# Declaring the final indirect row scatters into the output independent of one another

A Trainium2 kernel in Tile, reviewed for correctness before it was run.

## The reference

~~~python
import jax, jax.numpy as jnp
from jax import lax
import numpy as np
D_MODEL = 1024
BATCH = 1
SEQ = 1024
DEPTH = 1
D_CONV = D_MODEL // 2
D_POOL = D_MODEL // 2
D_SC = D_MODEL // 2
CONV_A_K = 31
SC_K = 3
POOL_WINDOWS = (2, 4, 8, 16)
N_POOL_GROUPS = len(POOL_WINDOWS)
POOL_GROUP_DIM = D_POOL // N_POOL_GROUPS
POOL_OUT_DIM = D_MODEL // N_POOL_GROUPS
MAX_WINDOW = max(POOL_WINDOWS)
N_BRANCH = 3
PROJ_SPLITS = (D_CONV, 2 * D_CONV, 2 * D_CONV + D_POOL, 2 * D_CONV + D_POOL + D_SC,
               2 * D_CONV + D_POOL + 2 * D_SC, 2 * D_CONV + D_POOL + 3 * D_SC)
D_IN_PROJ = 2 * D_CONV + D_POOL + 3 * D_SC + N_BRANCH * D_MODEL
N_MEM = 256
XATTN_HEADS = 4
XATTN_HEAD_DIM = D_MODEL // XATTN_HEADS
MOE_GROUPS = 4
EXPERTS_PER_GROUP = 4
N_EXPERTS = MOE_GROUPS * EXPERTS_PER_GROUP
EXPERT_TOP_K = 2
D_EXPERT = D_MODEL // 4
EPS = 1e-6
kernel_name = "hybrid_gated_conv_pool_shortconv_hiermoe"
def rmsnorm(x, g):
    xf = x.astype(jnp.float32)
    y = xf * lax.rsqrt(jnp.mean(xf * xf, axis=-1, keepdims=True) + EPS)
    return (y * g.astype(jnp.float32)).astype(x.dtype)
def layernorm(x, g, b):
    xf = x.astype(jnp.float32)
    mu = jnp.mean(xf, axis=-1, keepdims=True)
    var = jnp.mean(jnp.square(xf - mu), axis=-1, keepdims=True)
    y = (xf - mu) * lax.rsqrt(var + EPS)
    return (y * g.astype(jnp.float32) + b.astype(jnp.float32)).astype(x.dtype)
def causal_dwconv(u, w):
    k = w.shape[0]
    u_pad = jnp.pad(u, ((0, 0), (k - 1, 0), (0, 0)))
    return lax.conv_general_dilated(
        u_pad, w[:, None, :].astype(u.dtype), window_strides=(1,), padding='VALID',
        dimension_numbers=('NWC', 'WIO', 'NWC'), feature_group_count=u.shape[-1])
def multiscale_pool_minus_token(u):
    s = u.shape[1]
    uf = u.astype(jnp.float32)
    cs = jnp.cumsum(uf, axis=1)
    cs_pad = jnp.pad(cs, ((0, 0), (MAX_WINDOW, 0), (0, 0)))
    t = jnp.arange(s, dtype=jnp.int32)
    outs = []
    for i, w in enumerate(POOL_WINDOWS):
        c0, c1 = i * POOL_GROUP_DIM, (i + 1) * POOL_GROUP_DIM
        prev = cs_pad[:, MAX_WINDOW - w:MAX_WINDOW - w + s, c0:c1]
        cnt = jnp.minimum(t + 1, w).astype(jnp.float32)[None, :, None]
        outs.append((cs[:, :, c0:c1] - prev) / cnt - uf[:, :, c0:c1])
    return jnp.concatenate(outs, axis=-1).astype(u.dtype)
def gated_branch_mixer(h, w_in, conv_a_w, conv_a_b, ln_a_g, ln_a_b, w_a_out,
                       w_pool_grp, pool_scale, conv_c_w, w_c_out, w_o):
    bsz, s, _ = h.shape
    proj = h @ w_in
    a_val, a_gate, u_pool, c_x, c_b, c_c, g = jnp.split(proj, PROJ_SPLITS, axis=-1)
    a = a_val * jax.nn.sigmoid(a_gate)
    a = causal_dwconv(a, conv_a_w) + conv_a_b
    a = jax.nn.silu(layernorm(a, ln_a_g, ln_a_b)) @ w_a_out
    p = multiscale_pool_minus_token(u_pool).reshape(bsz, s, N_POOL_GROUPS, POOL_GROUP_DIM)
    p = jnp.einsum('bsgc,gco->bsgo', p, w_pool_grp).reshape(bsz, s, D_MODEL) * pool_scale
    c = (c_b * causal_dwconv(c_c * c_x, conv_c_w)) @ w_c_out
    gates = jax.nn.sigmoid(g).reshape(bsz, s, N_BRANCH, D_MODEL)
    merged = gates[:, :, 0] * a + gates[:, :, 1] * p + gates[:, :, 2] * c
    return merged @ w_o
def memory_cross_attention(h, mem_n, w_xq, w_xkv, w_xo):
    bsz, s, _ = h.shape
    q = (h @ w_xq).reshape(bsz, s, XATTN_HEADS, XATTN_HEAD_DIM)
    k, v = jnp.split(mem_n @ w_xkv, 2, axis=-1)
    k = k.reshape(bsz, N_MEM, XATTN_HEADS, XATTN_HEAD_DIM)
    v = v.reshape(bsz, N_MEM, XATTN_HEADS, XATTN_HEAD_DIM)
    scores = jnp.einsum('bshd,bmhd->bhsm', q, k).astype(jnp.float32) * (XATTN_HEAD_DIM ** -0.5)
    probs = jax.nn.softmax(scores, axis=-1).astype(v.dtype)
    o = jnp.einsum('bhsm,bmhd->bshd', probs, v).reshape(bsz, s, D_MODEL)
    return o @ w_xo
def hierarchical_moe(h, w_rg, b_rg, w_re, b_re, w_e_gate, w_e_up, w_e_down):
    bsz, s, d = h.shape
    t = h.reshape(-1, d)
    n = t.shape[0]
    p_grp = jax.nn.softmax((t @ w_rg + b_rg).astype(jnp.float32), axis=-1)
    g_val, g_idx = lax.top_k(p_grp, 1)
    le = (t @ w_re + b_re).astype(jnp.float32).reshape(n, MOE_GROUPS, EXPERTS_PER_GROUP)
    le_sel = jnp.take_along_axis(le, g_idx[:, :, None], axis=1)[:, 0]
    p_exp = jax.nn.softmax(le_sel, axis=-1)
    e_val, e_idx = lax.top_k(p_exp, EXPERT_TOP_K)
    e_val = e_val / jnp.sum(e_val, axis=-1, keepdims=True)
    weight = g_val * e_val
    eid = g_idx * EXPERTS_PER_GROUP + e_idx
    gate = jnp.sum(jax.nn.one_hot(eid, N_EXPERTS, dtype=jnp.float32) * weight[..., None], axis=1)
    act = jax.nn.silu(jnp.einsum('nd,edf->nef', t, w_e_gate)) * jnp.einsum('nd,edf->nef', t, w_e_up)
    act = act * gate[:, :, None].astype(act.dtype)
    out = jnp.einsum('nef,efd->nd', act, w_e_down)
    return out.reshape(bsz, s, d)
def setup_inputs(seed: int = 0) -> dict:
    key = jax.random.key(seed)
    ks = jax.random.split(key, 32)
    f32 = jnp.float32
    def nrm(k, shape, scale):
        return jax.random.normal(k, shape, f32) * scale
    def gain(k, shape):
        return 1.0 + 0.02 * jax.random.normal(k, shape, f32)
    L = DEPTH
    return {
        "x": nrm(ks[0], (BATCH, SEQ, D_MODEL), 1.0),
        "mem": nrm(ks[1], (BATCH, N_MEM, D_MODEL), 1.0),
        "norm_mix_g": gain(ks[2], (L, D_MODEL)),
        "w_in": nrm(ks[3], (L, D_MODEL, D_IN_PROJ), D_MODEL ** -0.5),
        "conv_a_w": nrm(ks[4], (L, CONV_A_K, D_CONV), CONV_A_K ** -0.5),
        "conv_a_b": nrm(ks[5], (L, D_CONV), 0.02),
        "ln_a_g": gain(ks[6], (L, D_CONV)),
        "ln_a_b": nrm(ks[7], (L, D_CONV), 0.02),
        "w_a_out": nrm(ks[8], (L, D_CONV, D_MODEL), D_CONV ** -0.5),
        "w_pool_grp": nrm(ks[9], (L, N_POOL_GROUPS, POOL_GROUP_DIM, POOL_OUT_DIM), POOL_GROUP_DIM ** -0.5),
        "pool_scale": gain(ks[10], (L, D_MODEL)),
        "conv_c_w": nrm(ks[11], (L, SC_K, D_SC), SC_K ** -0.5),
        "w_c_out": nrm(ks[12], (L, D_SC, D_MODEL), D_SC ** -0.5),
        "w_o": nrm(ks[13], (L, D_MODEL, D_MODEL), D_MODEL ** -0.5),
        "norm_x_g": gain(ks[14], (L, D_MODEL)),
        "norm_mem_g": gain(ks[15], (L, D_MODEL)),
        "w_xq": nrm(ks[16], (L, D_MODEL, D_MODEL), D_MODEL ** -0.5),
        "w_xkv": nrm(ks[17], (L, D_MODEL, 2 * D_MODEL), D_MODEL ** -0.5),
        "w_xo": nrm(ks[18], (L, D_MODEL, D_MODEL), D_MODEL ** -0.5),
        "norm_ffn_g": gain(ks[19], (L, D_MODEL)),
        "w_rg": nrm(ks[20], (L, D_MODEL, MOE_GROUPS), D_MODEL ** -0.5),
        "b_rg": nrm(ks[21], (L, MOE_GROUPS), 0.01),
        "w_re": nrm(ks[22], (L, D_MODEL, N_EXPERTS), D_MODEL ** -0.5),
        "b_re": nrm(ks[23], (L, N_EXPERTS), 0.01),
        "w_e_gate": nrm(ks[24], (L, N_EXPERTS, D_MODEL, D_EXPERT), D_MODEL ** -0.5),
        "w_e_up": nrm(ks[25], (L, N_EXPERTS, D_MODEL, D_EXPERT), D_MODEL ** -0.5),
        "w_e_down": nrm(ks[26], (L, N_EXPERTS, D_EXPERT, D_MODEL), D_EXPERT ** -0.5),
        "norm_f_g": gain(ks[27], (D_MODEL,)),
    }
def reference(x, mem, norm_mix_g, w_in, conv_a_w, conv_a_b, ln_a_g, ln_a_b, w_a_out,
              w_pool_grp, pool_scale, conv_c_w, w_c_out, w_o, norm_x_g, norm_mem_g,
              w_xq, w_xkv, w_xo, norm_ffn_g, w_rg, b_rg, w_re, b_re,
              w_e_gate, w_e_up, w_e_down, norm_f_g):
    for l in range(DEPTH):
        h = rmsnorm(x, norm_mix_g[l])
        x = x + gated_branch_mixer(h, w_in[l], conv_a_w[l], conv_a_b[l], ln_a_g[l], ln_a_b[l],
                                   w_a_out[l], w_pool_grp[l], pool_scale[l], conv_c_w[l],
                                   w_c_out[l], w_o[l])
        x = x + memory_cross_attention(rmsnorm(x, norm_x_g[l]), rmsnorm(mem, norm_mem_g[l]),
                                       w_xq[l], w_xkv[l], w_xo[l])
        x = x + hierarchical_moe(rmsnorm(x, norm_ffn_g[l]), w_rg[l], b_rg[l], w_re[l], b_re[l],
                                 w_e_gate[l], w_e_up[l], w_e_down[l])
    return rmsnorm(x, norm_f_g)
_drawn_inputs = setup_inputs
def setup_inputs(seed=0):
    import zlib
    import numpy as np
    out = dict(_drawn_inputs(seed))
    spreads = {}
    factors = {'conv_a_b': 2.671,
     'ln_a_g': 3.425,
     'ln_a_b': 3.757,
     'pool_scale': 4.154,
     'norm_x_g': 5.939,
     'norm_mem_g': 4.805,
     'b_rg': 64.0,
     'b_re': 64.0,
     'norm_f_g': 9.689,
     'norm_ffn_g': 8.0}
    for name, (base, spread) in spreads.items():
        noise = np.random.default_rng([zlib.crc32(name.encode()), seed]).standard_normal(out[name].shape)
        drawn = base * np.exp(spread * noise) if base else spread * noise
        out[name] = __import__('jax').numpy.asarray(drawn.astype(out[name].dtype))
    for name, factor in factors.items():
        out[name] = (out[name] * factor).astype(out[name].dtype)
    return out
~~~

## The kernel before

This version passed the check below.

Parts that the change does not touch are left out, as marked.

~~~python
from contextlib import ExitStack
import concourse.bass as bass
import concourse.tile as tile
from concourse import mybir
from concourse.bass import ds
from concourse.masks import make_identity
from concourse._compat import with_exitstack
F32 = mybir.dt.float32
F32R = mybir.dt.float32r
BF16 = mybir.dt.bfloat16
I32 = mybir.dt.int32
AF = mybir.ActivationFunctionType
OP = mybir.AluOpType
AX = mybir.AxisListType
PSUM = bass.MemoryType.PSUM
DRAM = bass.MemoryType.DRAM
P = 128
H = P // 2
D = 1024
S = 1024
KD = D // P
NT = S // P
NMEM = 256
NH = 4
NE = 16
TAPS = 31
PADA = TAPS - 1
PADP = 16
EPS = 1e-6
BIG = 1e30
NBLK = S // P
ORDER = [0, 4, 8, 12, 1, 5, 9, 13, 2, 6, 10, 14, 3, 7, 11, 15]
NF = 13
NB_MORE = NF * (NBLK - 2) + (NE - NF) * NBLK
CW = {}
# ... lines 36 to 40 left out
NCOL = _off
# ... lines 42 to 54 left out
class Stream:
# ... lines 56 to 67 left out
    def load_to(self, n):
        n = min(n, len(self.items))
        while self.n_dma < n:
# ... lines 71 to 73 left out
            if isinstance(r, tuple):
                pool, tag, nb = r
                r = pool.tile([P, D], F32, tag=tag, bufs=nb, name=f"raw{i}")
# ... lines 77 to 80 left out
    def split_to(self, n):
# ... lines 82 to 84 left out
        while self.n_split < n:
            i = self.n_split
            pool, th, tl, nb = self.rings_of(i)
            hi = pool.tile([P, D], F32R, tag=th, bufs=nb, name=f"wh{i}")
            lo = pool.tile([P, D], F32R, tag=tl, bufs=nb, name=f"wl{i}")
# ... lines 90 to 110 left out
def kernel_body(ctx: ExitStack, tc: tile.TileContext, x, mem, rows, cols, w_in, w_ac,
# ... lines 112 to 115 left out
    dram = ctx.enter_context(tc.tile_pool(name="dram", bufs=1, space=DRAM))
    kv_d = dram.tile([4, P, D], F32, name="kv_d")
    x1_d = dram.tile([S, D], F32, name="x1_d")
    t_d = dram.tile([S + P, D], F32, name="t_d")
    x2_d = dram.tile([S + P, D], F32, name="x2_d")
    blk_d = dram.tile([NB_MORE * P + P, 2], I32, name="blk_d")
    row_d = dram.tile([NB_MORE * P, 6], I32, name="row_d")
    const = ctx.enter_context(tc.tile_pool(name="const", bufs=1))
    psums = ctx.enter_context(ExitStack())
    acc = psums.enter_context(tc.tile_pool(name="acc", bufs=3, space=PSUM))
    sm = psums.enter_context(tc.tile_pool(name="sm", bufs=2, space=PSUM))
    small = ctx.enter_context(tc.tile_pool(name="small", bufs=2))
    minus_half = small.tile([P, 2 * NT], F32, tag="mh", bufs=1, name="minus_half")
    def acc_tile(name):
        t = acc.tile([P, D], F32, tag="acc", name=name)
        return t
    def halves(ap):
        return [ap[:, 0:512], ap[:, 512:1024]]
    ident = const.tile([P, P], F32, name="ident")
    colt = const.tile([P, NCOL + 1], F32, name="colt")
    onesm = const.tile([P, P], F32, name="onesm")
# ... lines 137 to 141 left out
    def rstd_of(ss, name, n=1, y=None, base=EPS):
        pool = small if y is None else mo
        v = pool.tile([P, NT], F32, tag="v", bufs=2, name=f"v_{name}")[:, :n]
        if y is None:
            y = pool.tile([P, NT], F32, tag="y", bufs=2, name=f"y_{name}")[:, :n]
# ... lines 147 to 149 left out
    def sumsq(src, junk, name):
        ss = small.tile([P, 1], F32, tag="ss", name=f"ss_{name}")
        act.activation(junk, src, AF.Square, accum_out=ss)
        return ss
    def transposes(src, name, n=8):
# ... lines 155 to 157 left out
        return ps
    def split_into(dst, src):
        act.copy(dst.hi, src)
        dve.tensor_tensor(dst.lo, src, dst.hi.bitcast(F32), op=OP.subtract)
    def chan_of(j):
        return merged[:, :, j * P:(j + 1) * P]
    def k8(ap):
        return ap.rearrange("p (k c) -> p k c", k=8)
    mix = ExitStack()
    hpool = mix.enter_context(tc.tile_pool(name="hpool", bufs=1, reuse_waits="tile"))
    hT = Split(hpool.tile([P, KD, S], F32R, name="hTh"), hpool.tile([P, KD, S], F32R, name="hTl"))
    wpool = mix.enter_context(tc.tile_pool(name="wpool", bufs=3, reuse_waits="tile"))
    pre = ExitStack()
    pp = pre.enter_context(tc.tile_pool(name="pp", bufs=1, reuse_waits="tile"))
    memT = Split(pp.tile([P, KD, NMEM], F32R, name="memTh"), pp.tile([P, KD, NMEM], F32R, name="memTl"))
    g_mix = pp.tile([P, D], F32, name="g_mix")
    xr = {}
    def load_rows(key, src, queue):
        t = pp.tile([P, D], F32, tag="xr", bufs=5, name=f"xr_{key}")
# ... lines 177 to 196 left out
    junk = pp.tile([P, D], F32, name="junk")
# ... lines 198 to 200 left out
    def prep_square(key, b, i, n):
        if i == 0:
            sums[b] = small.tile([P, n], F32, tag="ssb", name=f"ssb{b}")
# ... lines 204 to 206 left out
    def prep_scale(key, b, i, g):
        xn = pp.tile([P, D], F32, tag="xn", bufs=2, name=f"xn_{key}")
        dve.scalar_tensor_tensor(xn, xr[key], rstds[b][:, i:i + 1], g, op0=OP.mult, op1=OP.mult)
        xn_of[key] = xn
    def prep_tr(key):
        xn_of[key] = transposes(xn_of[key], key)
    def prep_ev(key, dst):
        split_into(dst, k8(xn_of.pop(key)))
    mps = [acc_tile(f"tr_m{h}") for h in range(2)]
    for i in range(2):
# ... lines 217 to 233 left out
    st.load_to(7)
    nc.sync.dma_start(g_mix, rows[0:1, :].to_broadcast([P, D]))
    prep_rstd("m", 2)
    rbm = pp.tile([P, NMEM], F32, name="rbm")
    diag = pp.tile([P, 2, P], F32, name="diag")
    for i in range(2):
        dve.tensor_scalar(diag[:, i, :], ident, rstds["m"][:, i:i + 1], None, op0=OP.mult)
    def mem_scale():
        ps = sm.tile([P, 512], F32, tag="sm", name="rbm_ps")
# ... lines 243 to 246 left out
    def at(step, f):
        xplan.setdefault(step, []).append(f)
    sq_at, rstd_at, sc_at = [0, 0, 1, 1, 4, 5, 6, 7], [1, 7], [3, 4, 5, 6, 9, 10, 11, 12]
    for t in range(NT):
# ... lines 251 to 265 left out
    W_ITEM = {}
    def add_item(key, ap):
        W_ITEM[key] = len(mst_items)
        mst_items.append((ap, None))
    def add_in(ct):
        add_item(("in", ct), w_in[ct])
    T_AV, T_AG, T_U, T_CX, T_CB, T_CC, T_GA, T_GP, T_GC = 0, 4, 8, 12, 16, 20, 24, 32, 40
# ... lines 273 to 296 left out
    for c in range(16):
# ... lines 298 to 320 left out
        if c % 4 == 3:
            ev = pp.tile([P, D], F32, tag="ev", bufs=2, name=f"kvev{c}")
# ... lines 323 to 330 left out
    mg_pool = ctx.enter_context(tc.tile_pool(name="mg", bufs=1, side="right", reuse_waits="tile"))
    merged = mg_pool.tile([P, NT, D], F32, name="merged")
    apool = ExitStack()
    ap_ = apool.enter_context(tc.tile_pool(name="convp", bufs=1, side="right", reuse_waits="tile"))
    mp = mix.enter_context(tc.tile_pool(name="mp", bufs=1, reuse_waits="tile"))
    def tmp_tile(name, w=D):
        t = mp.tile([P, D + PADP], F32, tag="tmp", bufs=4, name=name)
# ... lines 338 to 345 left out
    conv = [ap_.tile([P, S], F32, name=f"conv{i}") for i in range(4)]
    def queue_conv(i, glu):
        def tap0():
            dve.tensor_scalar(conv[i], glu[:, 0:S], col("conv_w", i * TAPS), col("conv_b", i),
                              op0=OP.mult, op1=OP.add)
        fillers.append(tap0)
        for k in range(1, TAPS):
            fillers.append(lambda k=k: dve.scalar_tensor_tensor(
                conv[i], glu[:, k:k + S], col("conv_w", i * TAPS + k), conv[i], op0=OP.mult, op1=OP.add))
    steps = []
    def proj(key, ev, nfill):
        def mm():
# ... lines 358 to 368 left out
            return ps
        steps.append((W_ITEM[key], mm, ev, nfill))
    sig = {}
    def ev_sig(key):
# ... lines 373 to 377 left out
    def stage_a(i):
        proj(("in", T_AG + i), ev_sig(("a", i)), 5)
        def ev(ps):
            glu = ap_.tile([P, PADA + S], F32, tag="glu", bufs=2, name=f"glu{i}")
# ... lines 382 to 385 left out
    def stage_p(g):
        w = 2 << g
        bh = mp.tile([P, S], F32R, tag="bh", bufs=4, name=f"ph{g}")
        bl = mp.tile([P, S], F32R, tag="bl", bufs=4, name=f"pl{g}")
# ... lines 390 to 412 left out
        for q in range(2):
# ... lines 414 to 419 left out
            def ev(ps, j=j):
                dve.scalar_tensor_tensor(chan_of(j), k8(ps), col("pool_s", j), k8(sig.pop(("p", j))),
                                         op0=OP.mult, op1=OP.mult)
            steps.append((W_ITEM[("pool", g)], mm, ev, 0))
    cbr = []
    def stage_c1(i):
# ... lines 426 to 439 left out
        def ev_b(ps):
            c = loc["c"]
            dve.tensor_tensor(c, ps, c, op=OP.mult)
            b = Split(mp.tile([P, S], F32R, tag="bh", bufs=4, name=f"cbh{i}"),
                      mp.tile([P, S], F32R, tag="bl", bufs=4, name=f"cbl{i}"))
            split_into(b, c)
            cbr.append(b)
        proj(("in", T_CX + i), ev_x, 6)
        proj(("in", T_CC + i), ev_c, 3)
        proj(("in", T_CB + i), ev_b, 5)
    def stage_out(br, tg, j, bvec):
# ... lines 451 to 458 left out
        def mm_halves():
            w = mst.get(W_ITEM[("out", br, j // 2)])
            pss = []
            for c0 in (0, 512):
                ps = sm.tile([P, 512], F32, tag="sm", name=f"pso{br}_{j}_{c0}")
                for k in range(4):
                    w0 = ((j % 2) * 4 + k) * P
                    mm3(nc, [ps], w[:, w0:w0 + P], [bvec[k][:, c0:c0 + 512]], k == 0, k == 3)
                pss.append(ps)
            return pss
        def ev_halves(pss):
# ... lines 470 to 475 left out
        if tg == T_GA and j == 7:
            steps.append((W_ITEM[("out", br, j // 2)], mm_halves, ev_halves, 0))
            return
        def ev(ps):
            s = sig.pop((br, j))
            dve.tensor_tensor(s, ps, s, op=OP.mult)
            dve.tensor_tensor(chan_of(j), chan_of(j), k8(s), op=OP.add)
        steps.append((W_ITEM[("out", br, j // 2)], mm, ev, 1))
    sbr = []
    def ln_queue():
        loc = {}
        def sum4(dst, srcs):
            dve.tensor_tensor(dst, srcs[0], srcs[1], op=OP.add)
            return [lambda s=s: dve.tensor_tensor(dst, dst, s, op=OP.add) for s in srcs[2:]]
        def f_sum():
            loc["t"] = tmp_tile("lnsum")
# ... lines 492 to 494 left out
        def f_red(h, name):
            ps = sm.tile([P, 512], F32, tag="sm", name=f"{name}{h}")
# ... lines 497 to 528 left out
        def f_silu():
            for i in range(4):
                act.activation(conv[i], conv[i], AF.Silu, scale=col("ln_g", i), bias=col("ln_b", i))
        fillers.append(f_sum)
        fillers.append(lambda: f_add(2))
        fillers.append(lambda: f_add(3))
        for h in range(2):
            fillers.append(lambda h=h: f_red(h, "mean"))
        for i in range(4):
            for h in range(2):
                fillers.append(lambda i=i, h=h: f_cen(i, h))
        for i in range(4):
            fillers.append(lambda i=i: f_sq(i))
        for h in range(2):
            fillers.append(lambda h=h: f_red(h, "var"))
        fillers.append(lambda: (f_rstd(0), f_rstd(1)))
        for h in range(2):
            fillers.append(lambda h=h: f_newton(h))
        for i in range(4):
            fillers.append(lambda i=i: f_z(i))
        fillers.append(f_silu)
    for g in range(4):
        stage_a(g)
# ... lines 552 to 561 left out
    def split_s():
        fill(len(fillers))
        for i in range(4):
            b = Split(mp.tile([P, S], F32R, tag="bh", bufs=4, name=f"sh{i}"),
                      mp.tile([P, S], F32R, tag="bl", bufs=4, name=f"sl{i}"))
            split_into(b, conv[i])
            sbr.append(b)
    a_items = [(w_o[k], None) for k in range(KD)] + [(kv_d[k], None) for k in range(2)] \
        + [(w_q[k], None) for k in range(KD)] + [(kv_d[2 + k], None) for k in range(2)] \
        + [(w_xo[k], None) for k in range(KD)] + [(w_e[e, q], None) for e in range(NE) for q in range(6)]
    for n, (wi, mm, ev, nf) in enumerate(steps):
# ... lines 573 to 575 left out
        if n == s_at:
            split_s()
            apool.close()
            w0p = ctx.enter_context(tc.tile_pool(name="w0p", bufs=1, side="right", reuse_waits="tile"))
# ... lines 580 to 582 left out
        if n == 2:
            for dst in (t_d, x2_d, out):
                nc.sync.dma_start(dst[S:S + P, :], zeros)
        ahead = max(s[0] for s in steps[:n + 3])
        mst.load_to(ahead + 2)
# ... lines 588 to 592 left out
    rp = ctx.enter_context(tc.tile_pool(name="rp", bufs=1, reuse_waits="tile"))
    att = ExitStack()
    xpool = att.enter_context(tc.tile_pool(name="xpool", bufs=1, reuse_waits="tile"))
    sml = att.enter_context(tc.tile_pool(name="sml", bufs=2, reuse_waits="tile"))
    atp = att.enter_context(tc.tile_pool(name="atp", bufs=1, reuse_waits="tile"))
    pool_e.memset(atp.tile([P, 64], F32, name="shift"), 0.0)
    ringp = ctx.enter_context(tc.tile_pool(name="ringp", bufs=1, side="right", reuse_waits="tile"))
    NB = 9
    ring_a = (w0p, "wh3", "wl3", 3)
    ring_b = (ringp, "wh9", "wl9", NB)
    I_KT, I_WQ, I_VT, I_XO, EW = 8, 10, 18, 20, 28
# ... lines 604 to 627 left out
    def ring_tile(i, name):
        pool, th, tl, nb = ring_a if i < 3 else ring_b
        return Split(pool.tile([P, D], F32R, tag=th, bufs=nb, name=f"{name}h{i}"),
                     pool.tile([P, D], F32R, tag=tl, bufs=nb, name=f"{name}l{i}"))
    grow = xpool.tile([P, D], F32, name="grow")
    w_rt = xpool.tile([P, KD, 20], F32, name="w_rt")
    b_rt = xpool.tile([P, 20], F32, name="b_rt")
    iota256 = xpool.tile([P, 256], F32, name="iota256")
    desc = xpool.tile([P, NE], F32, name="desc")
    trif = xpool.tile([P, P], F32, name="trif")
    tri = xpool.tile([P, P], BF16, name="tri")
    tokp = rp.tile([P, 2, NT], F32, name="tokp")
    tokr = rp.tile([P, 2, NT, 3], F32, name="tokr")
    ones = rp.tile([P, P], BF16, name="ones")
    oneh = xpool.tile([P, 2, NT, 2 * P], BF16, name="oneh")
    w12 = rp.tile([P, 2, NT], F32, name="w12")
    lg = rp.tile([P, NT, 20], F32, name="lg")
    s1 = rp.tile([P, NT, NE], F32, name="s1")
    s2 = rp.tile([P, NT, NE], F32, name="s2")
    gs = rp.tile([P, NT, 4], F32, name="gs")
    gm = rp.tile([P, NT], F32, name="gm")
    m1 = rp.tile([P, NT], F32, name="m1")
    m2 = rp.tile([P, NT], F32, name="m2")
    r12 = rp.tile([P, 2, NT], F32, name="r12")
    msum = rp.tile([P, NE], BF16, name="msum")
    idxf = rp.tile([P, 2, NE], F32, name="idxf")
    toki = rp.tile([P, 2, NE], I32, name="toki")
    wslot = rp.tile([P, 2, NE], F32, name="wslot")
    cnti = rp.tile([P, NE + 4], I32, name="cnti")
    cntf = rp.tile([P, NE + 4], F32, name="cntf")
    res = {}
    def res_load(g, src):
        t = atp.tile([P, D], F32, tag="res", bufs=3, name=f"res{g}")
        nc.sync.dma_start(t, src[(g % NT) * P:(g % NT + 1) * P, :])
        res[g] = t
    def routing_loads():
        nc.sync.dma_start(grow, rows[1:2, :].to_broadcast([P, D]))
        nc.sync.dma_start(w_rt, w_r)
        nc.sync.dma_start(b_rt, b_r.to_broadcast([P, 20]))
# ... lines 667 to 682 left out
    def row_tile(name):
        t = atp.tile([P, D], F32, tag="xn", bufs=3, name=name)
        return t
    def act_split(name):
        return Split(atp.tile([P, KD, P], F32R, tag="ah", bufs=2, name=f"ah{name}"),
                     atp.tile([P, KD, P], F32R, tag="al", bufs=2, name=f"al{name}"))
    def slot(t):
        return k8(merged[:, t, :])
    live = {}
    def post_norm(ps, g, dst, key):
        r = res[g]
        dve.tensor_tensor(r, ps, r, op=OP.add)
        t = g % NT
        nc.sync.dma_start(dst[t * P:(t + 1) * P, :], r)
        xn = row_tile(f"xn{key}{t}")
        return r, xn, sumsq(r, xn, f"{key}{t}")
# ... lines 699 to 707 left out
    def post_s(ps, t):
        sc = 1.0 / 16.0
        mx = sml.tile([P, NH], F32, tag="mx", name=f"mx{t}")
        sums = sml.tile([P, NH], F32, tag="sums", name=f"sums{t}")
        pr = row_tile(f"pr{t}")
        dve.tensor_reduce(mx, ps.rearrange("p (h m) -> p h m", h=NH), axis=AX.X, op=OP.max)
        dve.tensor_scalar(mx, mx, -sc, None, op0=OP.mult)
        for h in range(NH):
# ... lines 716 to 735 left out
    def first_max(vals, n, sel, mx, name):
        q = sml.tile([P, NE], F32, tag="fm", name=f"fm_{name}")
        qm = sml.tile([P, 1], F32, tag="fmm", name=f"fmm_{name}")
        dve.tensor_reduce(mx, vals, axis=AX.X, op=OP.max)
        dve.scalar_tensor_tensor(q[:, :n], vals, mx, desc[:, :n], op0=OP.is_equal, op1=OP.mult)
        dve.tensor_reduce(qm, q[:, :n], axis=AX.X, op=OP.max)
        dve.tensor_scalar(sel, q[:, :n], qm, None, op0=OP.is_equal)
    def v_tr(t):
# ... lines 744 to 750 left out
    def v_logits(t):
        pr = sm.tile([P, 512], F32, tag="sm", name=f"rt{t}")
        logits(pr, live.pop(("vt", t)), range(KD))
        v_choice(t, pr)
    def v_choice(t, pr):
        dve.scalar_tensor_tensor(lg[:, t, :], pr[:, 0:20], live.pop(("v", t)), b_rt, op0=OP.mult, op1=OP.add)
        gsel = sml.tile([P, 4], F32, tag="gsel", name=f"gsel{t}")
        first_max(lg[:, t, 0:4], 4, gs[:, t, :], gm[:, t:t + 1], f"g{t}")
        dve.tensor_scalar(gsel, gs[:, t, :], -1.0, BIG, op0=OP.add, op1=OP.mult)
        ml = sml.tile([P, 4, 4], F32, tag="ml", name=f"ml{t}")
# ... lines 761 to 766 left out
        both = sml.tile([P, NE], BF16, tag="both", name=f"both{t}")
        dve.tensor_tensor(both, s1[:, t, :], s2[:, t, :], op=OP.add)
        live["both", t] = both
    def v_rank(t):
        both = live.pop(("both", t))
        prk = sm.tile([P, 512], F32, tag="sm", name=f"rk{t}")
# ... lines 773 to 775 left out
        junk = sml.tile([P, NE], F32, tag="junk", name=f"junk{t}")
# ... lines 777 to 784 left out
        for k, s in ((0, s1), (1, s2)):
            si.append(sml.tile([P, 3, NE], BF16, tag=f"si{k}", name=f"si{k}_{t}"))
# ... lines 787 to 789 left out
    def v_slots(t):
        si = live.pop(("tok", t))
        pi = sm.tile([P, 512], F32, tag="sm", name=f"pi{t}")
# ... lines 793 to 797 left out
        flat = idxf.rearrange("p b e -> p (b e)")
        dst = toki.rearrange("p b e -> p (b e)") if t == NT - 1 else flat
        dve.tensor_tensor(dst, flat, pi[:, 0:2 * NE], op=OP.add)
    def act_split_of(t, parts=1):
        a = act_split(f"t{t}")
# ... lines 803 to 835 left out
    for i in range(KD):
# ... lines 837 to 848 left out
        dve.scalar_tensor_tensor(a.lo, ps, col("gx", i), a.hi.bitcast(F32), op0=OP.mult, op1=OP.subtract)
        wa.append(a)
        if i == 5:
            w_norm(7)
# ... lines 853 to 873 left out
    for j in range(KD):
# ... lines 875 to 888 left out
        split_into(b, ps)
        wv.append(b)
        if j == 1:
            s_norm(7)
# ... lines 893 to 896 left out
    for t in range(T7):
        for key, f in (((t + 1, 1), v_tr), ((t + 1, 3), v_logits), ((t + 1, 6), v_norm), ((t + 2, 0), v_rank), ((t + 2, 5), v_slots)):
            mid.setdefault(key, []).append(lambda t=t, f=f: f(t))
    for t in range(T7):
        ps = gemm("v", t, wv, mid)
# ... lines 902 to 913 left out
    ss = small.tile([P, 1], F32, tag="ss", name="ss_v7a")
    ss2 = small.tile([P, 1], F32, tag="ss", name="ss_v7b")
# ... lines 916 to 941 left out
    rt7 = sm.tile([P, 512], F32, tag="sm", name="rt7")
# ... lines 943 to 952 left out
    ET = mybir.EngineType
    CALC = [ET.PE, ET.Activation, ET.DVE]
    CALC_P = CALC + [ET.Pool]
    pc = sm.tile([P, 512], F32, tag="sm", name="pc")
    pe.matmul(pc[:, 0:NE], lhsT=ones, rhs=msum, start=True, stop=True)
    SLOTS = {"y": (0, 1, 2)}
# ... lines 959 to 972 left out
    def count_of(e, engines):
        return nc.values_load(cnti[0:1, ORDER[e]:ORDER[e] + 1], engines=engines, min_val=0, max_val=S)
    def by_rows(e, b, move, n=None):
        idx = tok_of_slot(e, b)
        if b == 0 or n:
            n = n or P
            move(n, idx[0:n])
            return
        with tc.If(count_of(e, [ET.Pool]) > P + H) as cmp:
            move(P, idx)
        with cmp.Else():
            move(H, idx[0:H])
    def gather_rows(dst, src, e, b, n=None):
        by_rows(e, b, n=n, move=lambda n, idx: pool_e.indirect_dma_start(
            out=dst[0:n], out_offset=None, in_=src[:, :], in_offset=bass.IndirectOffsetOnAxis(ap=idx, axis=0)))
    def add_rows(ys, idx):
        pool_e.indirect_dma_start(out=x2_d[:, :], out_offset=bass.IndirectOffsetOnAxis(ap=idx, axis=0),
                                  in_=ys, in_offset=None, compute_op=OP.add)
    def gather(e, b):
        x_slot[e, b] = x_free.pop(0)
        xg[e, b] = merged[:, x_slot[e, b], :]
        gather_rows(xg[e, b], t_d, e, b)
    def gathered_used(e, b):
        x_free.append(x_slot[e, b])
    gather(0, 0)
    dve.tensor_copy(cntf[:, 0:NE], pc[:, 0:NE])
    dve.tensor_reduce(cntf[:, NE:NE + 1], cntf[:, 0:NE], axis=AX.X, op=OP.max)
    dve.memset(cntf[:, NE + 1:], 0.0)
    dve.tensor_copy(cnti, cntf)
# ... lines 1002 to 1007 left out
    def x_tr(src, ps):
        for k in range(KD):
            pe.transpose(ps[k // 4][:, k % 4 * P:(k % 4 + 1) * P], src[:, k * P:(k + 1) * P], ident)
    def x_split(ps, dst):
        for h in range(2):
            split_into(dst[h], ps[h].rearrange("p (k c) -> p k c", k=4))
    def x_in(src, ps, dst):
        x_tr(src, ps)
        x_split(ps, dst)
    def gate_up(xs, w, ps):
        for h in range(2):
# ... lines 1019 to 1024 left out
    wfull = xpool.tile([P, 2, NT, NE], F32, name="wfull")
    wpart = xpool.tile([P, 2, NT, 3, NE], BF16, name="wpart")
    gv = xpool.tile([P, NT], F32, name="gv")
    e4 = xpool.tile([P, NT, 4], F32, name="e4")
# ... lines 1029 to 1032 left out
    act.activation(cntf[:, NE + 1:NE + 2], cntf[:, NE + 1:NE + 2], AF.Silu)
    dve.tensor_reduce(gv, e4, axis=AX.X, op=OP.add)
    dve.tensor_scalar(m1, m2, 1.0, None, op0=OP.add)
    dve.tensor_tensor(gv, gv, m1, op=OP.mult)
# ... lines 1037 to 1048 left out
    warm = sm.tile([P, 512], F32, tag="sm", name="warm")
# ... lines 1050 to 1053 left out
    pw = sm.tile([P, 512], F32, tag="sm", name="pw")
# ... lines 1055 to 1073 left out
    mo = ctx.enter_context(tc.tile_pool(name="mo", bufs=1, reuse_waits="tile"))
    def xs_tile(name):
        return [Split(mo.tile([P, 4, P], F32R, tag=f"xh{h}", bufs=2, name=f"xh{h}_{name}"),
                      mo.tile([P, 4, P], F32R, tag=f"xl{h}", bufs=2, name=f"xl{h}_{name}")) for h in range(2)]
    def act_of(ps, name):
        sg = mo.tile([P, 256], F32, tag="sg", bufs=2, name=f"sg{name}")
# ... lines 1080 to 1100 left out
    xs0 = next_in(0, [sm.tile([P, 512], F32, tag="sm", name=f"xe1_{h}") for h in range(2)])
    psums.close()
    bank = ctx.enter_context(tc.tile_pool(name="bank", bufs=1, space=PSUM))
    def bank_tile(name, tag="bank"):
        t = bank.tile([P, 512], F32, tag=tag, bufs={"bank": 5, "at": 1, "y": 2}[tag], name=name)
# ... lines 1106 to 1109 left out
    def act_tiles(name):
        return (at_all,
                Split(mo.tile([P, 2 * P], F32R, tag="aTh", bufs=3, name=f"aTh{name}"),
                      mo.tile([P, 2 * P], F32R, tag="aTl", bufs=3, name=f"aTl{name}")))
# ... lines 1114 to 1117 left out
    def down(ps, aT, w, h, fs=(0, 1)):
        for f in fs:
            mm3(nc, [ps[h]], aT[:, f * P:(f + 1) * P],
                [w[4 + f][:, h * 512:(h + 1) * 512]], f == 0, f == 1)
    def x_split_half(ps, dst):
        for h in range(2):
            src = ps[h].rearrange("p (k c) -> p k c", k=4)[:, :, 0:H]
            xh = dst[h].hi
            act.copy(xh[:, :, 0:H], src)
            dve.tensor_tensor(xh[:, :, H:P], src, xh[:, :, 0:H].bitcast(F32), op=OP.subtract)
    def gate_up_half(xs, w, ps):
        for h in range(2):
            for y in ("hi", "lo"):
                for k in range(4):
                    c0 = (k % 2) * 512
                    pe.matmul(ps, lhsT=xs[h].hi[:, k, :], rhs=getattr(w[2 * h + k // 2], y)[:, c0:c0 + 512],
                              start=(h, k, y) == (0, 0, "hi"), stop=(h, k, y) == (1, 3, "lo"))
        return ps
    def act_half(ps, e, buf):
        act.copy(buf[:, 0:256], ps[:, 0:256])
        dve.tensor_scalar(buf[:, 256:512], ps[:, 256:512], w_twice(e), None, op0=OP.mult)
    def act_tr_half(buf, ps, aT):
        for f in range(4):
            pe.matmul(ps[:, f * H:(f + 1) * H], lhsT=buf[:, f * P:(f + 1) * P], rhs=ident2, start=True, stop=True)
        s, a = buf[:, 512:640], buf[:, 640:768]
        act.activation(s, ps[:, 0:P], AF.Silu)
        dve.tensor_tensor(a, s, ps[:, P:2 * P], op=OP.mult)
        ah = aT.hi.rearrange("p (f c) -> p f c", f=2)
        a = a.rearrange("p (f c) -> p f c", f=2)
        act.copy(ah[:, :, 0:H], a)
        dve.tensor_tensor(ah[:, :, H:P], a, ah[:, :, 0:H].bitcast(F32), op=OP.subtract)
    def down_half(ps, aT, w):
        for h in range(2):
            for f in range(2):
                for y in ("hi", "lo"):
                    pe.matmul(ps[h], lhsT=aT.hi[:, f * P:(f + 1) * P], rhs=getattr(w[4 + f], y)[:, h * 512:(h + 1) * 512],
                              start=(f, y) == (0, "hi"), stop=(f, y) == (1, "lo"))
    def put_half(ps, e, buf):
        last_ones = e >= NF
        ys = fin[e, 1] if last_ones else mslot("y")
        for h in range(2):
            c = slice(h * 512, (h + 1) * 512)
            yh = ys[0:H, c]
            act.copy(buf[0:H, c], ps[h][H:P, :])
            if last_ones:
                dve.tensor_tensor(yh, ps[h][0:H, :], yh, op=OP.add)
                dve.tensor_tensor(yh, buf[0:H, c], yh, op=OP.add)
            else:
                dve.tensor_tensor(yh, ps[h][0:H, :], buf[0:H, c], op=OP.add)
        if not last_ones:
            by_rows(e, 1, lambda n, idx: add_rows(ys[0:n], idx), n=H)
    def y_out(ps, e, b):
        ys = mslot("y")
        for h in range(2):
            yh = ys[:, h * 512:(h + 1) * 512]
            if h == 1:
                dve.tensor_scalar(yh, ps[h], w_of_slot(e, b), None, op0=OP.mult)
            else:
                act.activation(yh, ps[h], AF.Copy, scale=w_of_slot(e, b))
        by_rows(e, b, lambda n, idx: add_rows(ys[0:n], idx), n=P)
    grow2 = mo.tile([P, D], F32, name="grow2")
    fjunk = mo.tile([P, D], BF16, name="fjunk")
    pa, aT = act_tiles("0")
    nsum = mo.tile([P, NT], F32, name="nsum")
    nrstd = mo.tile([P, NT], F32, name="nrstd")
    fsum = mo.tile([P, NE - NF, 2, 2], F32, name="fsum")
    frstd = mo.tile([P, NE - NF, 2], F32, name="frstd")
    N_ITEMS = EW + 6 * NE
    nat, fin, staged = {}, {}, {}
    def norm_load(t):
        pool, tag, nb = raw_of_ring(N_ITEMS + t)
        nat[t] = pool.tile([P, D], F32, tag=tag, bufs=nb, name=f"nat{t}")
        nc.sync.dma_start(nat[t], x2_d[t * P:(t + 1) * P, :])
    def norm_squares(*ts):
        for t in ts:
            act.activation(fjunk, nat[t], AF.Square, accum_out=nsum[:, t:t + 1])
    def norm_rstd(t0, t1):
        rstd_of(nsum[:, t0:t1], f"n{t0}", t1 - t0, nrstd[:, t0:t1])
    def norm_scale(*ts):
        for t in ts:
            r = nrstd[:, t:t + 1]
            dve.scalar_tensor_tensor(nat[t], nat[t], r, grow2, op0=OP.mult, op1=OP.mult)
            nc.sync.dma_start(out[t * P:(t + 1) * P, :], nat[t])
    def f_home(e, b):
        if (e, b) in ((NF, 0), (NF, 1), (NF + 1, 0)):
            return 2 * (e - NF) + b
        return x_slot[{(NF + 1, 1): (NF, 1), (NE - 1, 0): (NE - 1, 0), (NE - 1, 1): (NF + 1, 1)}[e, b]]
    def rows_in(e, b, n=None):
        t = merged[:, f_home(e, b), :]
        gather_rows(t, x2_d, e, b, n)
        fin[e, b] = t
    def rows_out(dst, e, b, n=None):
        by_rows(e, b, n=n, move=lambda n, idx: pool_e.indirect_dma_start(
            out=dst[:, :], out_offset=bass.IndirectOffsetOnAxis(ap=idx, axis=0), in_=fin[e, b][0:n], in_offset=None))
    def final_add(ps, e, b):
        for h in range(2):
            f = fin[e, b][:, h * 512:(h + 1) * 512]
            dve.scalar_tensor_tensor(f, ps[h], w_of_slot(e, b), f, op0=OP.mult, op1=OP.add)
    def y_keep(ps, e):
        staged[e] = merged[:, x_slot[NF + 1, 0], :]
        act.activation(staged[e][:, 0:512], ps[0], AF.Copy, scale=w_of_slot(e, 0))
        dve.tensor_scalar(staged[e][:, 512:1024], ps[1], w_of_slot(e, 0), None, op0=OP.mult)
    def kept_add(e):
        dve.tensor_tensor(fin[e, 0], fin[e, 0], staged[e], op=OP.add)
    def final_squares(e, b):
        for h in range(2):
            f = fin[e, b][:, h * 512:(h + 1) * 512]
            act.activation(fjunk[:, 0:512], f, AF.Square, accum_out=fsum[:, e - NF, b, h:h + 1])
    def final_rstd(e, b):
        ss = fsum[:, e - NF, b]
        pool_e.tensor_scalar(ss[:, 0:1], ss[:, 0:1], 1.0 / D, EPS, op0=OP.mult, op1=OP.add)
        rstd_of(ss[:, 1:2], f"f{e}_{b}", 1, frstd[:, e - NF, b:b + 1], base=ss[:, 0:1])
    def final_scale(e, b):
        f = fin[e, b]
        dve.scalar_tensor_tensor(f, f, frstd[:, e - NF, b:b + 1], grow2, op0=OP.mult, op1=OP.mult)
    def put(ps, e, b, half=None):
        if half is not None:
            put_half(ps, e, half)
        elif e < NF:
            y_out(ps, e, b)
        elif (e, b) == (NF, 0):
            y_keep(ps, e)
        else:
            final_add(ps, e, b)
        if b and NF <= e < E2:
            final_squares(e, b)
            final_rstd(e, b)
            final_scale(e, b)
    E0, E1, E2 = NF, NF + 1, NE - 1
    def hook(e, place):
        for f in HOOKS.get((e - NE, place), []):
            f()
    def rows_of(e):
        with tc.If(count_of(e, [ET.Pool]) > P):
            rows_out(out, e, 1)
        rows_out(out, e, 0)
    HOOKS = {
        (-3, "end"): [lambda: rows_in(E1, 0)],
        (-2, "end"): [lambda: rows_in(E2, 0), lambda: norm_squares(0, 1), lambda: norm_rstd(0, 2)],
        (-1, "act"): [lambda: norm_squares(2, 3), lambda: norm_rstd(2, 4), lambda: norm_scale(0, 1)],
        (-1, "put"): [lambda: kept_add(E0), lambda: norm_squares(4, 5), lambda: norm_rstd(4, 6), lambda: norm_scale(2, 3)],
        (-1, "gate"): [lambda: norm_squares(6, 7), lambda: norm_rstd(6, 8), lambda: norm_scale(4, 5)],
        (-1, "act1"): [lambda: final_squares(E0, 0), lambda: final_rstd(E0, 0), lambda: norm_scale(6, 7),
                       lambda: final_squares(E1, 0), lambda: final_rstd(E1, 0), lambda: final_scale(E0, 0),
                       lambda: rows_of(E0), lambda: final_scale(E1, 0), lambda: rows_of(E1)],
        (-1, "put0"): [lambda: final_squares(E2, 0), lambda: final_rstd(E2, 0)],
        (-1, "late"): [lambda: final_scale(E2, 0), lambda: rows_out(out, E2, 0)],
    }
    def two_blocks(e, half):
        own, end = e in (NF - 1, E2), e == E2
        n, q = (H, "h") if half else (P, "")
        src = xg[e, 1]
        xb = bank_pair(f"xb{q}{e}")
        x_tr(src, xb)
        (x_split_half if half else x_split)(xb, xs1)
        if last:
            down(yps, *last, 0, (0,))
        if e >= NF:
# ... lines 1276 to 1347 left out
    for e in range(NE):
# ... lines 1349 to 1355 left out
        if e == NF - 3:
            nc.sync.dma_start(grow2, rows[2:3, :].to_broadcast([P, D]))
        hook(e, "pre")
        yps = bank_pair(f"y{e}", "y") if last else None
# ... lines 1360 to 1385 left out
    with tc.If(nc.values_load(cnti[0:1, NE:NE + 1], min_val=0, max_val=S) > 2 * P):
        oxs = xs_tile("o")
        oraw = [merged[:, q, :] for q in range(7)]
        ow = [Split(ringp.tile([P, D], F32R, tag="wh9", bufs=NB, name=f"owh{q}"),
                    ringp.tile([P, D], F32R, tag="wl9", bufs=NB, name=f"owl{q}")) for q in range(6)]
        bt = mo.tile([P, 2], I32, name="bt")
        bw = mo.tile([P, 6], I32, name="bw")
# ... lines 1393 to 1431 left out
        for k in range(2):
            for t in range(NT):
                pool_e.indirect_dma_start(
                    out=blk_d[:, :], out_offset=bass.IndirectOffsetOnAxis(ap=posi[:, k, t:t + 1], axis=0),
                    in_=entry[:, k, t, :], in_offset=None)
        w_rows = w_e.rearrange("e q p d -> (e q p) d")
        with tc.For_i(0, NB_MORE * P, P) as r:
# ... lines 1439 to 1441 left out
            with tc.If(rv < S):
                for q in range(6):
                    pool_e.indirect_dma_start(out=oraw[1 + q], out_offset=None, in_=w_rows[:, :],
                                              in_offset=bass.IndirectOffsetOnAxis(ap=bw[:, q:q + 1], axis=0))
                pool_e.indirect_dma_start(out=oraw[0], out_offset=None, in_=t_d[:, :],
                                          in_offset=bass.IndirectOffsetOnAxis(ap=bt[:, 0:1], axis=0))
                for q in range(6):
                    split_into(ow[q], oraw[1 + q])
# ... lines 1450 to 1464 left out
_ARGS = ["x", "mem", "rows", "cols", "w_in", "w_ac", "w_pool", "w_o", "w_q", "w_kv", "w_xo", "w_r", "b_r", "w_e"]
def _layout(inputs):
# ... lines 1467 to 1480 left out
    a["mem"] = v["mem"][0]
    a["rows"] = np.stack([v["norm_mix_g"][0], v["norm_ffn_g"][0], v["norm_f_g"]])
    a["cols"] = np.concatenate([
        taps(v["conv_a_w"][0]), chan(v["conv_a_b"][0], 4), chan(v["ln_a_g"][0], 4), chan(v["ln_a_b"][0], 4),
        chan(v["pool_scale"][0], 8), taps(v["conv_c_w"][0]), chan(v["norm_x_g"][0], 8), chan(v["norm_ffn_g"][0], 8),
        chan(v["norm_mem_g"][0], 8), np.broadcast_to(cinv.reshape(1, 64), (P, 64))], axis=1)
    a["w_in"] = col_tiles(v["w_in"][0], KD)
    a["w_ac"] = np.stack([col_tiles(v[n][0], 4).reshape(4, 2, P, 512).transpose(0, 2, 1, 3).reshape(4, P, D)
# ... lines 1489 to 1493 left out
    a["w_xo"] = v["w_xo"][0].reshape(KD, P, D)
    a["w_r"] = np.concatenate([v["w_rg"][0], v["w_re"][0]], axis=1).reshape(KD, P, 20).transpose(1, 0, 2)
    a["b_r"] = np.concatenate([v["b_rg"], v["b_re"]], axis=1)
    gu = np.stack([v["w_e_gate"][0], v["w_e_up"][0]], axis=2).reshape(NE, 4, 2, P, 512)
    gu = gu.transpose(0, 1, 3, 2, 4).reshape(NE, 4, P, D)
    a["w_e"] = np.concatenate([gu, v["w_e_down"][0].reshape(NE, 2, P, D)], axis=1)[ORDER]
    return {n: np.ascontiguousarray(a[n]) for n in _ARGS}
def kernel(**inputs):
# ... lines 1502 to 1506 left out
    for name, a in _layout(inputs).items():
        arrays[f"in_{name}_dram"] = a
        args.append(nc.dram_tensor(f"in_{name}_dram", a.shape, mybir.dt.from_np(a.dtype), kind="ExternalInput").ap())
    args.append(nc.dram_tensor("out_0_dram", (S + P, D), F32, kind="ExternalOutput").ap())
# ... lines 1511 to 1515 left out
~~~

## The change

The last three experts' finished rows are written to the output by indirect DMAs on the Pool queue. Every one names `dst[:, :]` as its destination, so the dependency tracker makes each scatter wait for the one before. Their tokens differ, so the change collects the scatters in a list and declares each new one independent of all earlier ones. This should let their fixed completion latencies overlap at the end of the kernel.

~~~diff
--- before.py
+++ after.py
@@ -1182,9 +1182,9 @@
     nrstd = mo.tile([P, NT], F32, name="nrstd")
     fsum = mo.tile([P, NE - NF, 2, 2], F32, name="fsum")
     frstd = mo.tile([P, NE - NF, 2], F32, name="frstd")
     N_ITEMS = EW + 6 * NE
-    nat, fin, staged = {}, {}, {}
+    nat, fin, staged, scatters = {}, {}, {}, []
     def norm_load(t):
         pool, tag, nb = raw_of_ring(N_ITEMS + t)
         nat[t] = pool.tile([P, D], F32, tag=tag, bufs=nb, name=f"nat{t}")
         nc.sync.dma_start(nat[t], x2_d[t * P:(t + 1) * P, :])
@@ -1206,10 +1206,15 @@
         t = merged[:, f_home(e, b), :]
         gather_rows(t, x2_d, e, b, n)
         fin[e, b] = t
     def rows_out(dst, e, b, n=None):
-        by_rows(e, b, n=n, move=lambda n, idx: pool_e.indirect_dma_start(
-            out=dst[:, :], out_offset=bass.IndirectOffsetOnAxis(ap=idx, axis=0), in_=fin[e, b][0:n], in_offset=None))
+        def move(n, idx):
+            i = pool_e.indirect_dma_start(
+                out=dst[:, :], out_offset=bass.IndirectOffsetOnAxis(ap=idx, axis=0), in_=fin[e, b][0:n], in_offset=None)
+            for j in scatters:
+                tc.declare_no_dep(i.ins, j.ins, reason="different rows")
+            scatters.append(i)
+        by_rows(e, b, n=n, move=move)
     def final_add(ps, e, b):
         for h in range(2):
             f = fin[e, b][:, h * 512:(h + 1) * 512]
             dve.scalar_tensor_tensor(f, ps[h], w_of_slot(e, b), f, op0=OP.mult, op1=OP.add)
~~~

## The check

The check is the build for the chip, then a run in the instruction-level simulator with its race detector on. The run must end, and the outputs must be finite and agree with the reference within bounds. The ways it can end:

A. it passes
B. a data race: two accesses to the same memory (SBUF, PSUM or DRAM) that nothing orders, a PSUM bank conflict among them
C. a semaphore race: a wait that different increments can meet, or an increment or clear that is not ordered with a wait and can change what the wait sees
D. deadlock or hang: instructions wait on each other for ever, whether the build finds the cycle, the simulator stops, or the run times out
E. NaN or inf turns up in an output or on the way
F. wrong values: finite, but they differ from the reference by more than the check allows
G. a read of memory that was never written or still holds another tile's data, or an access out of bounds
H. the build refuses the kernel: no space, an operand or instruction that the hardware rules do not allow, or a check of the builder such as low-precision accumulation
I. the chip stops the program with an error

## The review, before the run

**What changes.** `rows_out` issues the same DMAs with the same operands. Only ordering changes: `tc.declare_no_dep(i.ins, j.ins, reason="different rows")` removes each edge from an earlier scatter. The claim must hold for every row that a scatter writes.

**Real token rows: disjoint.** `NF = 13`, so the scattered experts are `ORDER[13:16]` = 7, 11, 15, which lie in groups 1, 2 and 3. A token picks one group and two experts inside it, so no token belongs to two of these. Blocks 0 and 1 of one expert hold different slots. The If and Else moves of `by_rows` exclude each other.

**Padding rows: the doubtful place.** A scatter always moves whole blocks: `move(n, idx[0:n])` with n = 128 for block 0, and 128 or `H` = 64 for block 1. Unused slots need some index. `t_d` and `x2_d` are `S + P` rows, `out` has shape `(S + P, D)`, and `dst[S:S + P, :]` is zeroed. That points to 128 spill rows, with padded partition p aimed at S + p in every block. The line that initialises the indices is not shown.

With 1024 tokens, two choices and 16 experts, the mean count is 128. Biases of about 0.64 against logits of standard deviation about 8 move it little.
- An expert with count c < 128 pads partitions c..127 of block 0.
- One with 128 < c < 192 pads c−128..63 of block 1.

For example, counts of 120 and 115 both write spill rows S+120..S+127. Counts of 140 and 150 both write S+22..S+63. Of three experts, two must fall on the same side of 128, barring a count of exactly 128 or one of 192 and above. So some pair of scatters almost surely writes the same bytes of `out`.

**Does anything else order that pair?** Both come from Pool, but issue order is not completion order. The Trainium skill's page "DMA: Bandwidth & Descriptors" says that DMAs sharing a queue or engine are not ordered in their writes and that only the completion semaphore orders them. The removed edge was that wait.

Between `rows_of(E0)` and `rows_of(E1)`, the visible Pool work is a count load and branches. `final_scale(E1, 0)` is DVE work on another slice of `merged`. Homes in `merged` differ, so no slot reuse adds a wait. The spill values are harmless, but a detector working on bytes sees two unordered DRAM writes. One working on the declared pattern sees two whole-tensor writes.

**Scatter against `norm_scale`.** `nc.sync.dma_start(out[t * P:(t + 1) * P, :], nat[t])` must land before the scatters, which overwrite some of those rows. Those edges are not declared away. If the tracker lets the first full-tensor scatter supersede the eight earlier writers, later scatters would reach them only through the deleted edge. Pool program order would then help only if the earlier scatter ran. The first one sits under `tc.If(count_of(e, [ET.Pool]) > P)` and may be skipped. This is a second possible data race.

**Checked and found safe.**
- `fin[e, b]` is read after `final_scale`; that dependency is intact.
- `rows_in` and `add_rows` on `x2_d` are untouched.
- The lambda's arguments became a local `move` with the same signature, and `e`, `b`, `dst` bind per call.
- `scatters` is created before any call.
- No shape, dtype, slot or PSUM bank changes.
- Removing edges cannot form a cycle.
- Compared rows stay correct if the norm writes land first.

**Least trusted:** the reason string "different rows", because of padded slots. The main route to a pass is a detector that honours the declaration or treats one queue as ordered.

A 0.36, B 0.53, C 0.02, D 0.01, E 0.01, F 0.03, G 0.01, H 0.03, I 0.00

Forecast: B.

## The result

The version failed with a data race.

~~~text
RaceCondition: Single-core race (core 0)
WRITE(out_0_dram) without proper synchronization with prior op WRITE(out_0_dram) that updates DMASW1_49 to 144, but this WRITE only waited on DMASW1_49 >= 128. Both are SDMA packets (numbered per (queue, engine) ring, over the whole run, in the order their producers registered them): prior is packet #46 on SWDGE queue 0 (qPoolDynamic) engine 9; current is packet #47 on SWDGE queue 0 (qPoolDynamic) engine 9: same ring (engine 9), but no packet from #46 up to (not including) #47 carries DMB or WB, and a bit on the later packet itself orders nothing before it. Remedy: DMB or WB on the earlier pac [cut]
Prior Instruction I-12782 :  PL DMACopy wait:S[DVE_49]>=1069 out=[dt.float32@out_0_dram_set:[[1024, 1152], [1, 1024]]] in=[dt.float32@merged_808_set:[[8192, 128], [1, 1024]], dt.int32@toki_4475_set+7:[[32, 128], [1, 1]], R[Pool_last_index_12780]] queue=qPoolDynamic mode=Copy oob_is_err=True cce_op=AluOpType.bypass single_packet=False ant_dge_precooked=False  update:S[DMASW1_49]+=16
Current Instruction I-12814 :  PL DMACopy wait:S[DVE_49]>=1070 out=[dt.float32@out_0_dram_set:[[1024, 1152], [1, 1024]]] in=[dt.float32@merged_808_set+2048:[[8192, 128], [1, 1024]], dt.int32@toki_4475_set+11:[[32, 128], [1, 1]], R[Pool_last_index_12812]] queue=qPoolDynamic mode=Copy oob_is_err=True cce_op=AluOpType.bypass single_packet=False ant_dge_precooked=False  update:S[DMASW3_49]+=16
~~~

## The repair

A later version passed the same check. Against the failing version:

~~~diff
--- before.py
+++ after.py
@@ -1175,18 +1175,19 @@
             else:
                 act.activation(yh, ps[h], AF.Copy, scale=w_of_slot(e, b))
         by_rows(e, b, lambda n, idx: add_rows(ys[0:n], idx), n=P)
     grow2 = mo.tile([P, D], F32, name="grow2")
     fjunk = mo.tile([P, D], BF16, name="fjunk")
     pa, aT = act_tiles("0")
     nsum = mo.tile([P, NT], F32, name="nsum")
     nrstd = mo.tile([P, NT], F32, name="nrstd")
     fsum = mo.tile([P, NE - NF, 2, 2], F32, name="fsum")
+    between = mo.tile([P, 1], F32, name="between")
     frstd = mo.tile([P, NE - NF, 2], F32, name="frstd")
     N_ITEMS = EW + 6 * NE
     nat, fin, staged, scatters = {}, {}, {}, []
     def norm_load(t):
         pool, tag, nb = raw_of_ring(N_ITEMS + t)
         nat[t] = pool.tile([P, D], F32, tag=tag, bufs=nb, name=f"nat{t}")
         nc.sync.dma_start(nat[t], x2_d[t * P:(t + 1) * P, :])
     def norm_squares(*ts):
         for t in ts:
@@ -1202,20 +1203,22 @@
         if (e, b) in ((NF, 0), (NF, 1), (NF + 1, 0)):
             return 2 * (e - NF) + b
         return x_slot[{(NF + 1, 1): (NF, 1), (NE - 1, 0): (NE - 1, 0), (NE - 1, 1): (NF + 1, 1)}[e, b]]
     def rows_in(e, b, n=None):
         t = merged[:, f_home(e, b), :]
         gather_rows(t, x2_d, e, b, n)
         fin[e, b] = t
     def rows_out(dst, e, b, n=None):
         def move(n, idx):
+            pool_e.memset(between, 0.0)
             i = pool_e.indirect_dma_start(
-                out=dst[:, :], out_offset=bass.IndirectOffsetOnAxis(ap=idx, axis=0), in_=fin[e, b][0:n], in_offset=None)
+                out=dst[:, :], out_offset=bass.IndirectOffsetOnAxis(ap=idx, axis=0), in_=fin[e, b][0:n], in_offset=None,
+                bounds_check=S - 1, oob_is_err=False)
             for j in scatters:
                 tc.declare_no_dep(i.ins, j.ins, reason="different rows")
             scatters.append(i)
         by_rows(e, b, n=n, move=move)
     def final_add(ps, e, b):
         for h in range(2):
             f = fin[e, b][:, h * 512:(h + 1) * 512]
             dve.scalar_tensor_tensor(f, ps[h], w_of_slot(e, b), f, op0=OP.mult, op1=OP.add)
     def y_keep(ps, e):
~~~

## Which parts matter

Each of these was run through the same check:

- only the part of the repair at lines 1184 to 1184 (from `frstd = mo.tile([P, NE - NF, 2], F32, name="frstd")`) of the failing version: failed with a data race, as before

## Why

**The pair.** Both instructions named by the tool are 128-row indirect scatters into `out_0_dram` on the Pool queue. Their operands show which calls they are.

- I-12782 reads `merged_808_set` at offset 0 and `toki_4475_set+7`. `toki` is `[P, 2, NE]`, so +7 is block 0, column 7. `ORDER[13]` is 7 and `f_home(NF, 0)` gives slot 0. This is `rows_out(out, E0, 0)`.
- I-12814 reads `merged_808_set+2048` and `toki_4475_set+11`. `ORDER[14]` is 11 and `f_home(NF + 1, 0)` gives slot 2, which is 2 × 1024 elements. This is `rows_out(out, E1, 0)`.

**The missing wait.** Each scatter prints a wait on DVE only: `S[DVE_49]>=1069` and `S[DVE_49]>=1070`. That fits `final_scale(E0, 0)` and `final_scale(E1, 0)`, which supply their source rows. The earlier scatter raises DMASW1_49 from 128 to 144, which is its completion. The later one is covered only up to 128, the state before that completion. The wait for 144 was the edge that the change deleted with `tc.declare_no_dep(i.ins, j.ins, reason="different rows")`. The tool adds that sharing engine 9's ring orders nothing, because no packet from #46 up to #47 carries DMB or WB.

**Why the rows are not all different.** Tokens of experts 7 and 11 are disjoint, since a token's two experts lie in one group. But `move(n, idx[0:n])` moves all 128 slots of block 0, including unused ones. `out` has `S + P` rows, and `dst[S:S + P, :]` is zeroed as spill space. If unused slot p points to row S + p, two experts with counts below 128 both write spill rows from S plus the larger count up to S + 127. The line that fills unused indices is left out, so this step is inferred.

**The repair.** It keeps `declare_no_dep`, so the scatters stay unordered. It adds `bounds_check=S - 1, oob_is_err=False`. Read as dropping any row index above 1023 without an error, this stops the spill writes, and only disjoint token rows remain. On that reading the overlap is gone and the reason string becomes true. The zeros written earlier keep the spill rows finite.

The tile `between` serves only `pool_e.memset(between, 0.0)`. Adding the tile alone still failed with a data race. The memset touches only that tile, so no printed line makes it wait for a scatter. Nothing printed shows it restoring the lost edge.

**Not settled.**
- The memset and the bounds check were not run apart, so no run shows that the bounds check alone is enough, or what the memset adds.
- The expert counts and the overlapping bytes are not printed.
- The review's second suspicion, `norm_scale` writes against the scatters, is not what the tool reported. The repaired version passed with those writes unchanged.

## On a chip

The unordered writes are real on a chip: the skill page "DMA: Bandwidth & Descriptors" says DMAs sharing an engine and queue are not ordered in their writes, and that the completion semaphore is the ordering a kernel author has. If the shared bytes are only spill rows from S upward, which the code suggests but does not show in full, this overlap leaves the token rows right, and what the unused rows hold is uncertain. No chip run is shown.

## The review in hindsight

The review was right in letter, and in cause as far as the printed evidence goes. The step that decided it was separating real tokens from padding: "A scatter always moves whole blocks", followed by counts of 120 and 115 that share spill rows. It then asked what else ordered the pair, looked between `rows_of(E0)` and `rows_of(E1)`, and found only a count load and branches on Pool. The reported pair lies exactly there.

It also did not accept the shared Pool queue as an order, which the tool's remark about engine 9 bears out.

Its second route, `norm_scale` against the scatters, was marked as a possibility only and is not what the tool printed. The 0.36 left for a pass rested on a detector that honours the declaration or treats one queue as ordered; this detector did neither for this pair.

## What to carry to other kernels

Before declaring two indirect scatters independent, list every row index they can carry, padded slots included, not only the indices that hold real data. If padding shares a spill area, the scatters can overlap there even when their real rows differ. Being issued from one queue does not order two DMA writes; check whether the later one waits on the earlier one's completion.
